# A change to a kernel

A Trainium2 kernel in Tile. Each change is traced through the code before it is run; then its result is given, and at the end why.

## The inputs

From the reference program:

~~~python
D_MODEL = 1024
BATCH = 1
SEQ = 256
DEPTH = 2
GRID_W = 64
CTX_LEN = 256
HEAD_DIM = 64
A_Q_HEADS = 16
A_KV_HEADS = 4
A_GROUP = A_Q_HEADS // A_KV_HEADS
WINDOW = 128
BLOCK = 128
B_HEADS = D_MODEL // (2 * HEAD_DIM)
N_EXPERTS = 16
N_GROUPS = 4
GROUP_SIZE = N_EXPERTS // N_GROUPS
TOP_K = 2
GROUP_SCORE_K = 2
D_EXPERT = D_MODEL // 2
ROPE_THETA = 10000.0
N_A_LAYERS = (DEPTH + 1) // 2
N_B_LAYERS = DEPTH // 2
DEEPNORM_ALPHA = (2 * DEPTH) ** 0.25
DEEPNORM_BETA = (8 * DEPTH) ** -0.25
LN_EPS = 1e-6
SUBLN_EPS = 1e-5
NEG_INF = -1e30
ATTN_SCALE = HEAD_DIM ** -0.5
kernel_name = "hybrid_swa_diffattn_sharedrouter_moe_dit"
F32 = jnp.float32
_drawn_inputs = setup_inputs
def setup_inputs(seed: int = 0) -> dict:
    key = jax.random.key(seed)
    ks = jax.random.split(key, 22)
    def nrm(k, shape, scale):
        return jax.random.normal(k, shape, F32) * scale
    D = D_MODEL
    qa = A_Q_HEADS * HEAD_DIM
    kva = A_KV_HEADS * HEAD_DIM
    dq = B_HEADS * 2 * HEAD_DIM
    return {
        "x": nrm(ks[0], (BATCH, SEQ, D), 1.0),
        "c": nrm(ks[1], (BATCH, D), 1.0),
        "ctx": nrm(ks[2], (BATCH, CTX_LEN, D), 1.0),
        "c_ctx": nrm(ks[3], (D,), 1.0),
        "w_ada": nrm(ks[4], (DEPTH, D, 6 * D), 0.5 * D ** -0.5),
        "b_ada": nrm(ks[5], (DEPTH, 6 * D), 0.02),
        "wqkv_a": nrm(ks[6], (N_A_LAYERS, D, qa + 2 * kva), D ** -0.5),
        "wo_a": nrm(ks[7], (N_A_LAYERS, qa, D), qa ** -0.5 * DEEPNORM_BETA),
        "sink_a": nrm(ks[8], (N_A_LAYERS, A_Q_HEADS), 0.5),
        "wqkv_b": nrm(ks[9], (N_B_LAYERS, D, 3 * dq), D ** -0.5),
        "wo_b": nrm(ks[10], (N_B_LAYERS, dq, D), dq ** -0.5 * DEEPNORM_BETA),
        "lambda_b": nrm(ks[11], (N_B_LAYERS, 4, HEAD_DIM), 0.1),
        "subln_b": 1.0 + nrm(ks[12], (N_B_LAYERS, 2 * HEAD_DIM), 0.02),
        "ln_attn_g": 1.0 + nrm(ks[13], (DEPTH, D), 0.02),
        "ln_attn_b": nrm(ks[14], (DEPTH, D), 0.02),
        "ln_ffn_g": 1.0 + nrm(ks[15], (DEPTH, D), 0.02),
        "ln_ffn_b": nrm(ks[16], (DEPTH, D), 0.02),
        "w_router": nrm(ks[17], (D, N_EXPERTS), D ** -0.5),
        "router_bias": nrm(ks[18], (N_EXPERTS,), 0.01),
        "w_gate": nrm(ks[19], (DEPTH, N_EXPERTS, D, D_EXPERT), D ** -0.5),
        "w_up": nrm(ks[20], (DEPTH, N_EXPERTS, D, D_EXPERT), D ** -0.5),
        "w_down": nrm(ks[21], (DEPTH, N_EXPERTS, D_EXPERT, D), D_EXPERT ** -0.5 * DEEPNORM_BETA),
    }
def setup_inputs(seed=0):
    import zlib
    import numpy as np
    out = dict(_drawn_inputs(seed))
    spreads = {}
    factors = {'b_ada': 3.048,
     'sink_a': 43.319,
     'lambda_b': 5.329,
     'subln_b': 113.424,
     'router_bias': 2.817}
    for name, (base, spread) in spreads.items():
        noise = np.random.default_rng([zlib.crc32(name.encode()), seed]).standard_normal(out[name].shape)
        drawn = base * np.exp(spread * noise) if base else spread * noise
        out[name] = __import__('jax').numpy.asarray(drawn.astype(out[name].dtype))
    for name, factor in factors.items():
        out[name] = (out[name] * factor).astype(out[name].dtype)
    return out
~~~

## The kernel

This version passes the check below. Parts that the changes do not touch are left out, as marked.

~~~python
import math
from contextlib import ExitStack
import concourse.bass as bass
import concourse.tile as tile
from concourse import mybir
from concourse.bass import ds
from concourse._compat import with_exitstack
FT = mybir.dt.float32
FR = mybir.dt.float32r
BF = mybir.dt.bfloat16
I32 = mybir.dt.int32
AF = mybir.ActivationFunctionType
OP = mybir.AluOpType
AX = mybir.AxisListType
D = 1024
NT = 4
ALPHA = 4.0 ** 0.25
LAM_INIT = 0.8 - 0.6 * math.exp(-0.3)
NEG = -1e30
BIG = 4096
SCALE = 0.125
C_ID, C_TRI, C_ONE, C_M0, C_M1 = 0, 128, 256, 384, 512
C_HALF = 642
C_V = 643
C_E512 = 651
C_L = 667
# ... lines 27 to 30 left out
C_COS = 956
C_SIN = 1084
C_LOW = 1212
C_QM2 = 1340
NCON = 1341
NPAR = 561
@with_exitstack
def backbone(ctx: ExitStack, tc: tile.TileContext, xin, cv, consts, params, w_ada, lnrows, wqkv_a, wo_a,
             wqkv_b, wo_b, w_gu, w_dn, out, dbg=None):
    nc = tc.nc
    RING, WMIX, WMOE, DEEP, EARLY = 5, 2, 2, 2, 1
    keep = ctx.enter_context(tc.tile_pool(name="keep", bufs=1))
    ring = ctx.enter_context(tc.tile_pool(name="ring", bufs=RING))
    psum = ctx.enter_context(tc.tile_pool(name="psum", bufs=2, space=bass.MemoryType.PSUM))
    small = ctx.enter_context(tc.tile_pool(name="small", bufs=4))
    BANKS = {"b": 6, "tp": 2}
    def bank(tag="b"):
        return psum.tile([128, 512], FT, tag=tag, name=tag, bufs=BANKS[tag])
    def after(i, first, reason, wait=True):
        kind = mybir.DependencyClass.Sync if wait else mybir.DependencyClass.NoSync
        tc.add_manual_dep(i.ins, first.ins.name, mybir.DependencyInfo(kind, mybir.DependencyReason.DATA), reason=reason)
    def show(name, ap):
        if dbg is not None and name in dbg:
            nc.gpsimd.dma_start(dbg[name], ap)
    stream = []
# ... lines 56 to 59 left out
    ORDER = [list(range(16)), [4 * g + i for i in (3, 2, 1, 0) for g in (3, 2, 1, 0)]]
    def experts(l):
        r = []
        for i, e in enumerate(ORDER[l]):
            r += [("gu", l, e, 0), ("gu", l, e, 1)]
            if i:
                r.append(("dn", l, ORDER[l][i - 1]))
        return r + [("dn", l, ORDER[l][15])]
# ... lines 68 to 73 left out
    ready = {}
    state = {"next": 0, "routed": False, "stop": 999, "behind": None}
    used, loads = {}, []
    pools = [[ring, RING, len(stream), None]]
    lent = {}
    def pump(most=99):
        while state["next"] < min(len(stream), state["stop"]) and most > 0:
            for p in pools:
                if p[1] and state["next"] < p[2]:
                    break
            else:
# ... lines 85 to 91 left out
            t = p[0].tile([128, 4096], FT, tag="w", name="w")[:, :src.shape[1]]
            if key[0] in ("gu", "dn") and key[1] == 1 and state["routed"]:
                e = key[2]
                if e not in used:
# ... lines 96 to 100 left out
            if state["behind"] is not None:
                tc.add_manual_dep(load.ins, state["behind"].ins.name,
                                  mybir.DependencyInfo(mybir.DependencyClass.Sync, mybir.DependencyReason.DATA),
                                  reason="more urgent transfers first")
                state["behind"] = None
            if len(loads) > DEEP:
                tc.add_manual_dep(load.ins, loads[-1 - DEEP].ins.name,
# ... lines 108 to 112 left out
    def weight(*key):
        return ready[key]
    def done(*key):
        del ready[key]
        lent.pop(key)[1] += 1
        pump()
    def widen(name, n, last):
        cm = tc.tile_pool(name=name, bufs=n, side="right")
        pools.append([cm.__enter__(), n, stream.index(last) + 1, cm])
        pump()
    def narrow():
        while len(pools) > 1:
            pools.pop()[3].__exit__(None, None, None)
    con = keep.tile([128, NCON], FT, name="con")
    hpools, opools = [tc.tile_pool(name="hpool0", bufs=1)], [tc.tile_pool(name="opool0", bufs=1)]
    H0, O0 = hpools[0].__enter__(), opools[0].__enter__()
    cvr = O0.tile([16, 128], FT, name="cvr", bufs=1)
    X = keep.tile([128, NT, D], FT, name="X")
    par = keep.tile([128, NPAR], FT, name="par")
# ... lines 132 to 152 left out
    mhalf = keep.tile([128, 1], FT, name="mhalf")
# ... lines 154 to 157 left out
    modc = keep.tile([128, 2, 2, 48], FT, name="modc")
    cst = O0.tile([128, 8, 32], FT, name="cst")
    nc.vector.memset(cst, 0.0)
    sl = O0.tile([16, 128], FT, name="sl", bufs=1)
# ... lines 162 to 167 left out
    lam = keep.tile([128, 8], FT, name="lam")
    lscr = O0.tile([128, 64], FT, name="lscr", bufs=1)
# ... lines 170 to 176 left out
    subg = keep.tile([128, 1], FT, name="subg")
    nc.vector.tensor_scalar(subg, colt[:, 128:129], 1.0 - LAM_INIT, None, op0=OP.mult)
    def ada(P, l, s):
# ... lines 180 to 186 left out
        tmp = P.tile([128, 512], FT, name="adat", bufs=1)
# ... lines 188 to 192 left out
        m = small.tile([128, 2, 4], FT, name="adam")
        nc.vector.tensor_reduce(m, p2.rearrange("p (j c r) -> p r j c", j=4, c=4)[:, 0:2], op=OP.add, axis=AX.X)
        nc.vector.tensor_add(modc[:, l, :, 4 * s:4 * s + 4], m, b[:, None, :].to_broadcast([128, 2, 4]))
    def mod_rows(P, l):
# ... lines 197 to 201 left out
        bt = small.tile([128, 2, 8], FT, name="bt", bufs=1)
# ... lines 203 to 207 left out
        mr = P.tile([96, 128], FT, name="mr", bufs=1)
        nc.vector.tensor_copy(mr, pt[:96, :128])
        nc.gpsimd.dma_start(modD[l], mr)
    def row_bcast(pool, l, v, z, name, eng=nc.gpsimd):
        t = pool.tile([128, D], FT, name=name, bufs=1)
        src = modD[l][48 * z + 8 * v:48 * z + 8 * v + 8, :].rearrange("a b -> (a b)")
        eng.dma_start(t, src[None, :].to_broadcast([128, D]))
        return t
    def mod_bcast(H, l, z):
        return [row_bcast(H, l, v, z, f"h{i}") for i, v in enumerate((2, 4, 3))]
    def first_rows(H, l):
        return mod_bcast(H, l, 0) + [ln_bcast(H, l, 0, "h3")]
    def features(H):
        t = [H.tile([128, D], FT, name=f"h{i}") for i in range(4)]
        return [t[c // 2][:, 512 * (c % 2):512 * (c % 2) + 512] for c in range(8)]
    def ln_bcast(pool, l, i, name, eng=nc.gpsimd):
        t = pool.tile([128, D], FT, name=name, bufs=1)
        eng.dma_start(t, lnrows[l, i:i + 1, :].to_broadcast([128, D]))
        return t
    def transposed(hT, c0, c1):
        for c in range(c0, c1):
            pt = bank("tp")
            for t in range(NT):
                nc.tensor.transpose(pt[:, 128 * t:128 * t + 128], X[:, t, 128 * c:128 * c + 128], ident)
            if c % 2:
                nc.vector.tensor_copy(hT[c], pt)
            else:
                nc.scalar.activation(hT[c], pt, AF.Copy)
    def halves(x, hi, lo):
        return (nc.scalar.activation(hi, x, AF.Copy),
                nc.vector.tensor_tensor(lo, x, hi.bitcast(FT), op=OP.subtract))
    def modulate(pool, H, xT, l, p0, p1, hi, lo):
        sc = small.tile([128, 2, 8], FT, name="sc1", bufs=2)
        nc.vector.tensor_scalar(sc[:, :, 2 * p0:2 * p1], modc[:, l, :, 8 + 2 * p0:8 + 2 * p1], 1.0, None, op0=OP.add)
        for p in range(p0, p1):
            h = pool.tile([128, 2, 512], FT, name="hm", bufs=2)
# ... lines 244 to 249 left out
            hi.append(pool.tile([128, 2, 512], FR, name=f"hi{p}", bufs=1))
            lo.append(H.tile([128, 2, 512], FR, name=f"h{p}", bufs=1))
            for i in range(2):
                halves(h[:, i, :], hi[p][:, i, :], lo[p][:, i, :])
    def project3(pool, ps, hi, lo, w, ts, k0=0, k1=8, between=None):
        steps = []
        for k in range(k0, k1):
            if between:
                between(k)
            wh = pool.tile([128, 512], FR, name="wh", bufs=2)
            wl = pool.tile([128, 512], FR, name="wl", bufs=2)
# ... lines 261 to 264 left out
            for t, p in zip(ts, ps):
                for j, wh, wl in steps:
                    for i, (x, y) in enumerate(((hi, wh), (lo, wh), (hi, wl))):
                        nc.tensor.matmul(p, x[j // 2][:, j % 2, 128 * t:128 * t + 128], y, start=j == 0 and i == 0,
                                         stop=j == 7 and i == 2)
            steps = []
    def rope(pool, ps, dst, t, nh, dup=1):
        cos = con[:, C_COS + 64 * t:C_COS + 64 * t + 64]
        sin = con[:, C_SIN + 64 * t:C_SIN + 64 * t + 64].rearrange("p (r b d) -> p r b d", r=2, b=2)
        t1 = pool.tile([128, 512], FT, name="rt1", bufs=2)
        t2 = pool.tile([128, 512], FT, name="rt2", bufs=1)
# ... lines 276 to 293 left out
    def rstd_of(var, eps, n, both=False):
        r = small.tile([128, n], FT, name="rstd")
        nc.vector.tensor_scalar(r, var, eps, None, op0=OP.add)
        r2 = small.tile([128, n], FT, name="rstd2")
        i = nc.gpsimd.tensor_tensor(r2, r, mhalf.to_broadcast([128, n]), op=OP.pow)
        return (r2, i) if both else r2
    def attention_a(A, H, qT):
        kk = [A.tile([128, 4, 512], FR, name=f"kk{i}", bufs=1) for i in range(2)]
        va = A.tile([128, NT, 256], FT, name="va", bufs=1)
        idr = A.tile([128, 128], FR, name="idr", bufs=1)
        nc.scalar.activation(idr, ident, AF.Copy)
        todo = list(rest)
        def next_ada(n=1):
            for _ in range(n):
                if todo:
                    _, l, s = todo.pop(0)
                    ada(A, l, s)
                    if s == 11:
                        mod_rows(A, l)
        with tc.tile_pool(name="proj", bufs=1) as P:
# ... lines 314 to 331 left out
            def keys(t):
                kd = qT[:, t, :256]
                ks = [P.tile([128, 512], FR, name="ks", bufs=2).rearrange("p (v a d) -> p v a d", v=4, a=2)
# ... lines 335 to 347 left out
            def between(s, k):
                if s == 0 and 0 < k < 5:
                    keys(k - 1)
                if k in (2, 4, 6):
                    next_ada()
# ... lines 353 to 363 left out
        with tc.tile_pool(name="core", bufs=1) as P:
            return heads_a(P, H, qT, kk, va, idr, next_ada, todo)
    def heads_a(P, H, qT, kk, va, idr, next_ada, todo):
        masks = P.tile([128, 3, 128], BF, name="masks", bufs=1)
        nc.vector.tensor_copy(masks[:, 0], ident)
        nc.vector.tensor_copy(masks[:, 1:3], con[:, C_M0:C_M0 + 256].rearrange("p (a b) -> p a b", a=2))
        def queries(c, t):
            qs = P.tile([128, 4, 2, 2, 64], FR, name="qs", bufs=1)
            qq = P.tile([128, 2, 4, 128], FR, name="qq", bufs=2)
# ... lines 373 to 384 left out
        class Unit:
            def __init__(self, n, qq, c, t, i):
                self.c, self.t, self.i, self.kv, self.qq = c, t, i, 2 * c + i, qq
                self.pr = [p[:, j, :] for p in [H.tile([128, 2, 512], FT, name=f"h{2 * (n % 2) + j}") for j in range(2)]
                           for j in range(2)]
                self.k0, self.nk = (0, 512) if t < 2 else (256, 256)
                self.mx = small.tile([128, 4], FT, name="mx")
                self.nm = small.tile([128, 4], FT, name="nm")
                self.dm = small.tile([128, 3, 4], FT, name="dm")
                self.pT = []
            def score(self, g):
                c, t, nk = self.c, self.t, self.nk
                ps = bank()
                for j in range(2):
                    nc.tensor.matmul(ps[:, :nk], self.qq[:, self.i, g],
                                     kk[j][:, self.kv, self.k0:self.k0 + nk], start=j == 0, stop=j == 1 and t > 1)
                if t < 2:
                    m0 = 128 - 128 * t
                    nc.tensor.matmul(ps[:, m0:m0 + 128], masks[:, 0], masks[:, 1 + t], start=False, stop=True)
                nc.vector.tensor_reduce(self.mx[:, g:g + 1], ps[:, :nk], op=OP.max, axis=AX.X)
                nm = self.nm[:, g:g + 1]
# ... lines 406 to 409 left out
            def sums(self):
                dm = self.dm
                nc.vector.tensor_sub(dm[:, 0], self.nm, nsink[:, 4 * self.kv:4 * self.kv + 4])
                nc.scalar.activation(dm[:, 1], dm[:, 0], AF.Exp)
                nc.vector.tensor_add(dm[:, 1], dm[:, 1], dm[:, 2])
                nc.vector.reciprocal(self.rp[:, self.i, :], dm[:, 1])
            def turn(self, kc):
                if kc >= self.nk // 128:
                    return
                pt = bank("tp")
                for g in range(4):
                    nc.tensor.transpose(pt[:, 128 * g:128 * g + 128], self.pr[g][:, 128 * kc:128 * kc + 128], ident)
                pT = P.tile([128, 512], FT, name="pT", bufs=8)
                if kc % 2:
                    nc.vector.tensor_copy(pT, pt)
                else:
                    nc.scalar.activation(pT, pt, AF.Copy)
                self.pT.append(pT)
        def denominators(u):
            rB = P.tile([128, 4, 2, 64], FT, name="rB", bufs=1)
            nc.gpsimd.tensor_copy(rB, u.rp.rearrange("p i g -> p g i")[:, :, :, None].to_broadcast([128, 4, 2, 64]))
            pr = bank("tp")
            for g in range(4):
                nc.tensor.transpose(pr[:, 128 * g:128 * g + 128], rB[:, g].rearrange("p i d -> p (i d)"), ident)
            rT = P.tile([128, 512], FT, name="rT", bufs=2)
            nc.scalar.activation(rT, pr, AF.Copy)
            return rT
        def values(us, rT):
            c, t = us[0].c, us[0].t
            po = bank()
            n = us[0].nk // 128
            for kc in range(n):
                for j in range(2):
                    kv = us[j].kv
                    nc.tensor.matmul(po[64 * j:64 * j + 64, :], va[:, us[0].k0 // 128 + kc, 64 * kv:64 * kv + 64],
                                     us[j].pT[kc], start=kc == 0, stop=kc == n - 1, tile_position=(0, 64 * j))
            nc.vector.tensor_mul(qT[:, 4 * c:4 * c + 4, 128 * t:128 * t + 128], po.rearrange("p (g q) -> p g q", g=4),
                                 rT.rearrange("p (g q) -> p g q", g=4))
# ... lines 448 to 451 left out
        for n, key in enumerate(order + [None]):
            u = Unit(n, qq, *key) if key else None
            if u and u.i == 0:
                rp = small.tile([128, 2, 4], FT, name="rp")
# ... lines 456 to 464 left out
            if u:
                u.sums()
            rT = denominators(prev) if prev and prev.i == 1 else None
            if n % 4 != 3:
                next_ada()
            if rT is not None:
                values((pair, prev), rT)
            if u and u.i == 0:
                ahead = queries(*order[n + 2][:2]) if n + 2 < len(order) else None
            elif u:
# ... lines 475 to 478 left out
    def attention_b(A, H, O, L, hi, lo, oT, ps):
        kT = A.tile([128, 8, 512], FT, name="kT", bufs=1)
        vb = A.tile([128, NT, D], FT, name="vb", bufs=1)
        with tc.tile_pool(name="projb", bufs=1) as P:
            for s in (2, 3, 4, 5, 0, 1):
# ... lines 484 to 488 left out
                for t in ts:
# ... lines 490 to 492 left out
                    q = P.tile([128, 512], FT, name="q", bufs=2)
# ... lines 494 to 504 left out
        with tc.tile_pool(name="coreb", bufs=1) as P:
            late = heads_b(P, O, L, kT, vb, oT)
        return rows, late
    def heads_b(P, O, L, kT, vb, oT):
        G = last_rows(P, 0, nc.sync)
        def update(j, behind):
            x = X[:, j // 4, 512 * (j // 2 % 2):512 * (j // 2 % 2) + 512]
            g = G[:, j % 2, 512 * (j // 2 % 2):512 * (j // 2 % 2) + 512]
            after(nc.gpsimd.tensor_tensor(x, x, g, op=OP.add if j % 2 else OP.mult), behind, "not urgent")
        qzs = [P.tile([128, 2, 128], FT, name=f"qz{i}", bufs=1) for i in range(4)]
        for qz in qzs:
# ... lines 516 to 518 left out
        class Unit:
            def __init__(self, n, t, h):
                self.t, self.h = t, h
                self.qz = qzs[n % 4]
                self.pr = L.tile([128, 2, 512], FT, name=f"lo{n % 4}")
                self.nm = small.tile([128, 2], FT, name="nmb")
                self.mx = small.tile([128, 2], FT, name="mxb")
                self.den = small.tile([128, 2], FT, name="denb")
# ... lines 527 to 529 left out
                if h % 4 == 0:
                    state["dd"] = small.tile([128, 4], FT, name="dd")
                self.dd = state["dd"]
            def score(self, m):
                ps = bank()
                nc.tensor.matmul(ps, self.qz[:, m, :], kT[:, self.h, :], start=True, stop=True)
                nc.vector.tensor_reduce(self.mx[:, m:m + 1], ps, op=OP.max, axis=AX.X)
                nc.vector.tensor_scalar(self.nm[:, m:m + 1], self.mx[:, m:m + 1], -SCALE, None, op0=OP.mult)
                nc.scalar.activation(self.pr[:, m, :], ps, AF.Exp, bias=self.nm[:, m:m + 1], scale=SCALE,
                                     accum_out=self.den[:, m:m + 1])
            def mixed(self):
                den, j = self.den, self.h % 4
                cf = small.tile([128, 2], FT, name="cfb")
                nc.vector.reciprocal(cf[:, 0:1], den[:, 1:2])
                nc.vector.reciprocal(self.dd[:, j:j + 1], den[:, 0:1])
                nc.vector.scalar_tensor_tensor(cf[:, 1:2], den[:, 0:1], cf[:, 0:1], nlam, op0=OP.mult, op1=OP.mult)
                return nc.vector.scalar_tensor_tensor(self.pr[:, 0, :], self.pr[:, 1, :], cf[:, 1:2], self.pr[:, 0, :],
                                                      op0=OP.mult, op1=OP.add)
            def turn(self):
                pt = bank("tp")
                for kc in range(4):
                    nc.tensor.transpose(pt[:, 128 * kc:128 * kc + 128], self.pr[:, 0, 128 * kc:128 * kc + 128], ident)
                self.aT = P.tile([128, 512], FT, name="aT", bufs=3)
                nc.scalar.activation(self.aT, pt, AF.Copy)
            def value(self):
                j = self.h % 4
                if j == 0:
                    state["po"] = bank()
                po = state["po"]
                for kc in range(4):
                    nc.tensor.matmul(po[:, 128 * j:128 * j + 128], self.aT[:, 128 * kc:128 * kc + 128],
                                     vb[:, kc, 128 * self.h:128 * self.h + 128], start=kc == 0, stop=kc == 3)
                return normed_heads(self, po) if j == 3 else None
        def normed_heads(u, po):
            t, s = u.t, u.h // 4
            od = O.tile([128, 4, 128], FT, name="od", bufs=2)
            nc.vector.tensor_tensor(od, po.rearrange("p (h d) -> p h d", h=4),
                                    u.dd[:, :, None].to_broadcast([128, 4, 128]), op=OP.mult)
            sq = P.tile([128, 128], FT, name="sq", bufs=1)
            ss = small.tile([128, 4], FT, name="ss")
            for j in range(4):
                nc.scalar.activation(sq, od[:, j, :], AF.Square, accum_out=ss[:, j:j + 1])
            ms = small.tile([128, 4], FT, name="ms")
            nc.vector.tensor_scalar(ms, ss, 1.0 / 128, None, op0=OP.mult)
            r = rstd_of(ms, 1e-5, 4)
            nc.gpsimd.tensor_mul(od, od, r[:, :, None].to_broadcast([128, 4, 128]))
            def rest():
                pt = bank("tp")
                for j in range(4):
                    nc.tensor.transpose(pt[:, 128 * j:128 * j + 128], od[:, j, :], ident)
                nc.scalar.activation(oT[:, 4 * s:4 * s + 4, 128 * t:128 * t + 128],
                                     pt.rearrange("p (j k) -> p j k", j=4), AF.Copy, scale=subg)
            return rest
        keys = [(t, h) for t in range(2) for h in range(8)]
        us, later = [], []
        for n in range(len(keys) + 3):
            if n < len(keys):
                us.append(Unit(n, *keys[n]))
                us[n].score(0)
            if 0 <= n - 2 < len(keys):
                us[n - 2].turn()
            if n < len(keys):
                us[n].score(1)
                i = us[n].mixed()
                if n > 3 and n < 12:
                    update(n - 4, i)
            if later and later[0][0] <= n:
                later.pop(0)[1]()
            if 0 <= n - 3 < len(keys):
                r = us[n - 3].value()
                if r:
                    later.append((n + 2, r))
        return [r for _, r in later]
    gates = [keep.tile([128, 2, NT], FT, name="gates")] * 2
    ixx = [keep.tile([128, 128], I32, name="ixx")] * 2
    ixy = [keep.tile([128, 128], I32, name="ixy")] * 2
    ixz = [keep.tile([128, 128], I32, name="ixz")] * 2
    nch = [keep.tile([128, 16], I32, name="nch")] * 2
    def mix_out(P, H, l, oT, name, nt, rows, late=()):
        w = [weight(name, n).rearrange("p (k n) -> p k n", k=8) for n in range(2)]
        g = rows[3]
        b = ln_bcast(P, l, 1, "lnb")
        R = Router(P, l, nt)
        stats = {}
        def attended(t):
            z = t // 2
            if t == 2:
                rows[:3] = mod_bcast(H, l, 1)
            st = small.tile([128, 2, 6], FT, name="bst")
            for n in range(2):
                ps = bank()
                for k in range(8):
                    nc.tensor.matmul(ps, oT[:, k, 128 * t:128 * t + 128], w[n][:, k, :], start=k == 0, stop=k == 7)
                    if k == 1:
                        R.flush()
                if t == 0 and n == 0:
                    for r in late:
                        r()
                if n:
                    if t == 0:
                        R.sums()
                    R.turn(t, 0)
                    if t:
                        R.choose(t - 1)
                elif t:
                    R.turn(t - 1, 1)
                    normalise(t - 1)
                tm = P.tile([128, 512], FT, name="tm", bufs=2)
                u = X[:, t, 512 * n:512 * n + 512]
                nc.vector.tensor_tensor(tm, ps, rows[0][:, 512 * n:512 * n + 512], op=OP.mult)
                i = nc.vector.scalar_tensor_tensor(u, u, ALPHA, tm, op0=OP.mult, op1=OP.add)
                nc.vector.bn_stats(st[:, n, :], u)
            if t and t < nt - 1:
                R.place(t - 1, i)
            if t == nt - 1:
                done(name, 0)
                done(name, 1)
            mv = small.tile([128, 2], FT, name="bmv")
            nc.vector.bn_aggr(mv, st.rearrange("p a b -> p (a b)"))
            r = rstd_of(mv[:, 1:2], 1e-6, 1)
            nm = small.tile([128, 1], FT, name="nmr")
            nc.vector.scalar_tensor_tensor(nm, mv[:, 0:1], -1.0, r, op0=OP.mult, op1=OP.mult)
            stats[t] = r, nm, rows[1], rows[2]
            return R.scaled(t, r, nm)
        def normalise(t):
            r, nm, a2, b2 = stats.pop(t)
            x = X[:, t, :]
            h2 = P.tile([128, D], FT, name="h2", bufs=2)
            dst = x2D[l][256 * t:256 * t + 256, :].rearrange("(p s) d -> p s d", s=2)
            if t < nt - 1:
                nc.scalar.activation(x, x, AF.Identity, scale=r, bias=nm)
            def rows2(eng, q, behind=None):
                i = eng.tensor_mul(h2[:, q], x[:, q], a2[:, q])
                if behind:
                    after(i, behind, "less urgent", False)
                eng.tensor_add(h2[:, q], h2[:, q], b2[:, q])
            if t < nt - 1:
                rows2(nc.vector, slice(0, 512))
                rows2(nc.gpsimd, slice(512, 1024))
                nc.scalar.dma_start(dst, h2.rearrange("p (s d) -> p s d", s=2))
                nc.gpsimd.tensor_mul(x, x, g)
                nc.gpsimd.tensor_add(x, x, b)
                return
            for n in range(2):
                q = slice(512 * n, 512 * n + 512)
                nc.scalar.activation(x[:, q], x[:, q], AF.Identity, scale=r, bias=nm)
            R.choose(t)
            rows2(nc.gpsimd, slice(0, 512))
            nc.scalar.dma_start(dst[:, 0], h2[:, :512])
            rows2(nc.gpsimd, slice(512, 768))
            rows2(nc.vector, slice(768, 1024), R.chose)
            nc.scalar.dma_start(dst[:, 1], h2[:, 512:])
        def last(t):
            x = X[:, t, :]
            after(nc.vector.tensor_mul(x, x, g), R.end, "less urgent", False)
            nc.vector.tensor_add(x, x, b)
        for t in range(nt):
            i = attended(t)
        R.turn(nt - 1, 1)
        R.flush()
        R.place(nt - 2, i)
        normalise(nt - 1)
        R.place(nt - 1)
        R.finish()
        last(nt - 1)
    class Router:
        def __init__(self, P, l, nt):
            self.P, self.l, self.nt = P, l, nt
            self.sel = P.tile([128, nt, 16], FT, name="r_sel", bufs=1)
            self.s = P.tile([128, nt, 16], FT, name="r_s", bufs=1)
            self.lists = bank()
            self.w = P.tile([128, nt // 2, 8, 32], FT, name="r_w", bufs=1)
            self.c = P.tile([128, nt // 2, 32], FT, name="r_c", bufs=1)
            self.off = {}
            self.pend = []
            self.turned = None
            for z in range(nt // 2):
                for i, c0 in enumerate((32, 24)):
                    nc.vector.tensor_mul(self.w[:, z, :, 16 * i:16 * i + 16], wr,
                                         modc[:, l, z, c0:c0 + 8, None].to_broadcast([128, 8, 16]))
            self.wk = P.tile([128, nt // 2, 32], FT, name="r_wk", bufs=1)
            nc.vector.tensor_reduce(self.wk, self.w.rearrange("p z k e -> p z e k"), op=OP.add, axis=AX.X)
        def sums(self):
            nz = self.nt // 2
            pc = bank()
            nc.tensor.matmul(pc[:, :32 * nz], ones, self.wk.rearrange("p z e -> p (z e)"), start=True, stop=True)
            nc.vector.tensor_copy(self.c, pc[:, :32 * nz].rearrange("p (z e) -> p z e", z=nz))
        def sm(self, shape, name, dt=FT, bufs=1):
            return self.P.tile([128] + shape, dt, name="r_" + name, bufs=bufs)
        def ranks(self, v, n, name):
            vj = v[:, :, None, :].to_broadcast([128, n, 4, 4])
            vi = v[:, :, :, None].to_broadcast([128, n, 4, 4])
            L = con[:, C_L:C_L + 16].rearrange("p (i j) -> p i j", i=4)
            c = self.sm([n, 4, 2, 4], name + "cp")
            nc.vector.tensor_tensor(c[:, :, :, 1], vj, vi, op=OP.is_equal)
            nc.vector.tensor_tensor(c[:, :, :, 0], vj, vi, op=OP.is_gt)
            nc.vector.tensor_tensor(c[:, :, :, 1], c[:, :, :, 1], L[:, None].to_broadcast([128, n, 4, 4]), op=OP.mult)
            r = self.sm([n, 4], name + "rk")
            nc.vector.tensor_reduce(r, c.rearrange("p n i a j -> p n i (a j)"), op=OP.add, axis=AX.X)
            return r
        def turn(self, t, n):
            z = t // 2
            hr = self.P.tile([128, 4, 128], FT, name="hr", bufs=2)
            pt = bank("tp")
            for j in range(4):
                self.turned = nc.tensor.transpose(pt[:, 128 * j:128 * j + 128],
                                                  X[:, t, 512 * n + 128 * j:512 * n + 128 * j + 128], ident)
            nc.scalar.activation(hr, pt.rearrange("p (j k) -> p j k", j=4), AF.Copy)
            def logits():
                if n == 0:
                    self.pl = bank()
                pl = self.pl
                for j in range(4):
                    self.logit = nc.tensor.matmul(pl[:, :16], hr[:, j, :], self.w[:, z, 4 * n + j, 0:16],
                                                  start=n == 0 and j == 0, stop=n == 1 and j == 3)
                if n:
                    r, o = self.off.pop(t)
                    nc.vector.scalar_tensor_tensor(self.s[:, t], pl[:, :16], r, o, op0=OP.mult, op1=OP.add)
                    nc.scalar.activation(self.s[:, t], self.s[:, t], AF.Sigmoid)
            self.pend.append(logits)
        def flush(self):
            while self.pend:
                self.pend.pop(0)()
        def scaled(self, t, r, nm):
            z = t // 2
            o = self.sm([16], "off", bufs=2)
            i = nc.vector.scalar_tensor_tensor(o, self.c[:, z, 0:16], nm, self.c[:, z, 16:32], op0=OP.mult, op1=OP.add)
            self.off[t] = r, o
            return i
        def choose(self, t):
            sm = self.sm
            s = self.s[:, t, :]
            bi = sm([16], "b")
            nc.vector.tensor_add(bi, s, rb)
            bg = bi.rearrange("p (g i) -> p g i", i=4)
            rk = self.ranks(bg, 4, "e")
            bm = sm([4, 4], "bm")
            nc.vector.scalar_tensor_tensor(bm, rk, 1.5, bg, op0=OP.is_lt, op1=OP.mult)
            gs = sm([1, 4], "gs")
            nc.vector.tensor_reduce(gs[:, 0], bm, op=OP.add, axis=AX.X)
            gr = self.ranks(gs, 1, "g")
            gsel = sm([4], "gsel")
            nc.vector.tensor_scalar(gsel, gr[:, 0], 0.5, None, op0=OP.is_lt)
            gb = gsel[:, :, None].to_broadcast([128, 4, 4])
            sel = self.sel
            nc.vector.scalar_tensor_tensor(sel[:, t].rearrange("p (g i) -> p g i", i=4), rk, 1.5, gb,
                                           op0=OP.is_lt, op1=OP.mult)
            selk = sm([2, 16], "selk")
            for k in range(2):
                self.chose = nc.vector.scalar_tensor_tensor(selk[:, k].rearrange("p (g i) -> p g i", i=4), rk, float(k), gb,
                                               op0=OP.is_equal, op1=OP.mult)
            self.chosen = selk
        def place(self, t, behind=None):
            sm, sel, selk = self.sm, self.sel, self.chosen
            pos = bank()
            i = nc.tensor.matmul(pos[:, :16], ident, con[:, C_E512:C_E512 + 16], start=True, stop=False)
            after(i, self.logit if t == self.nt - 1 else self.turned, "more urgent", False)
            for u in range(t):
                nc.tensor.matmul(pos[:, :16], ones, sel[:, u, :], start=False, stop=False)
            nc.tensor.matmul(pos[:, :16], tri, sel[:, t, :], start=False, stop=True)
            aw = sm([2, 16], "aw")
            i = nc.vector.tensor_mul(aw, selk, pos[:, None, :16].to_broadcast([128, 2, 16]))
            if behind:
                after(i, behind, "less urgent", False)
            ai = sm([2], "ai", I32)
            with nc.allow_low_precision("whole numbers below 8192"):
                nc.vector.tensor_reduce(ai, aw, op=OP.add, axis=AX.X)
            rc = sm([2, 2], "rc", I32)
            nc.vector.tensor_scalar(rc[:, 0], ai, 6, None, op0=OP.arith_shift_right)
            nc.vector.tensor_scalar(rc[:, 1], ai, 63, None, op0=OP.bitwise_and)
            rcf = sm([2, 2], "rcf")
            nc.vector.tensor_copy(rcf, rc)
            for k in range(2):
                oh = sm([2, 128], "oh", bufs=2)
                nc.vector.tensor_scalar(oh[:, 0], con[:, C_I64:C_I64 + 128], rcf[:, 1, k:k + 1], None, op0=OP.is_equal)
                v = C_V + 2 * t + k
                self.lastop = nc.vector.tensor_scalar(oh[:, 1], con[:, C_I128:C_I128 + 128], rcf[:, 0, k:k + 1],
                                                      con[:, v:v + 1], op0=OP.is_equal, op1=OP.mult)
                i = nc.tensor.matmul(self.lists[:, :128], oh[:, 0], oh[:, 1], start=t == 0 and k == 0,
                                     stop=t == self.nt - 1 and k == 1)
                after(i, self.logit, "more urgent", False)
            if t < self.nt - 1:
                self.weights(t, selk)
            self.last = t, selk
        def weights(self, t, selk):
            sm = self.sm
            sw = sm([2, 16], "sw")
            after(nc.vector.tensor_mul(sw, selk, self.s[:, None, t, :].to_broadcast([128, 2, 16])), self.lastop,
                  "more urgent", False)
            sk = sm([2], "sk")
            nc.vector.tensor_reduce(sk, sw, op=OP.add, axis=AX.X)
            den = sm([1], "den")
            nc.vector.tensor_add(den, sk[:, 0:1], sk[:, 1:2])
            nc.vector.reciprocal(den, den)
            nc.vector.tensor_scalar(gates[self.l][:, :, t], sk, den, None, op0=OP.mult)
        def finish(self):
            l, nt = self.l, self.nt
            pl = self.lists[:, :128]
            nc.vector.tensor_scalar(ixy[l], pl, con[:, C_HM1:C_HM1 + 1], None, op0=OP.add)
            ix = nc.vector.tensor_scalar(ixx[l], ixy[l], 0xffff - 1024, None, op0=OP.bitwise_and)
            pcount = bank()
            for t in range(nt):
                i = nc.tensor.matmul(pcount[:, :16], ones, self.sel[:, t, :], start=t == 0, stop=t == nt - 1)
                after(i, self.logit, "more urgent", False)
            cnt = self.sm([16], "cnt")
            after(nc.vector.tensor_copy(cnt, pcount[:, :16]), self.lastop, "more urgent", False)
            cc = self.sm([16, 16], "cc", bufs=1)
            nc.vector.tensor_tensor(cc, cnt[:, :, None].to_broadcast([128, 16, 16]),
                                    con[:, None, C_C32:C_C32 + 16].to_broadcast([128, 16, 16]), op=OP.is_gt)
            with nc.allow_low_precision("whole numbers up to 16"):
                after(nc.vector.tensor_reduce(nch[l], cc, op=OP.add, axis=AX.X), ix, "more urgent", False)
            pls = self.sm([128], "pls", bufs=1)
            nc.vector.tensor_copy(pls, pl)
            pz = bank()
            nc.tensor.matmul(pz[:, :128], con[:, C_LOW:C_LOW + 128], pls, start=True, stop=True)
            self.end = nc.vector.tensor_scalar(ixz[l], pz[:, :128], 2.0, con[:, C_QM2:C_QM2 + 1], op0=OP.mult, op1=OP.add)
            self.weights(*self.last)
    def moe(P, H, l):
        ntok = 512 // (l + 1)
        N0, N1, AHEAD0, AHEAD1 = 4, 3, 3, 2
        order = ORDER[l]
        bufs = [None] * 8
        for i in range(4):
            b = H.tile([128, D], FT, name=f"h{i}")
            bufs[i], bufs[4 + i] = b[:, :512], b[:, 512:]
        scat = []
        def gather(dst, ix):
            nc.gpsimd.indirect_dma_start(
                out=dst, out_offset=None, in_=x2D[l], in_offset=bass.IndirectOffsetOnAxis(ap=ix, axis=0),
                bounds_check=2 * ntok - 1, oob_is_err=False)
        def load_x(xg, xT):
            px = bank("tp")
            for kk in range(4):
                nc.tensor.transpose(px[:, 128 * kk:128 * kk + 128], xg[:, 128 * kk:128 * kk + 128], ident)
            nc.vector.tensor_copy(xT, px.rearrange("p (k s) -> p k s", k=4))
        def act(ph, sg, n):
            nc.scalar.activation(sg[:, :n], ph[:, 0:n], AF.Silu)
            nc.vector.tensor_mul(sg[:, :n], ph[:, n:2 * n], sg[:, :n])
        def gate_up(ph, xT, wg, sg, between=None):
            for hf in range(2):
                w = wg[hf].rearrange("p (k f n) -> p k f n", k=4, f=2)
                for kk in range(4):
                    for f in range(2):
                        nc.tensor.matmul(ph[64 * f:64 * f + 64, :], xT[:, kk, 64 * hf:64 * hf + 64], w[:, kk, f, :],
                                         start=hf == 0 and kk == 0, stop=hf == 1 and kk == 3, tile_position=(0, 64 * f))
                if between and hf == 0:
                    between()
            act(ph, sg, 256)
        def turn(hh, hT, n=2):
            pt = bank("tp")
            for j in range(n):
                nc.tensor.transpose(pt[:, 128 * j:128 * j + 128], hh[:, 128 * j:128 * j + 128], ident)
            nc.vector.tensor_copy(hT[:, :128 * n], pt[:, :128 * n])
        def scatter(y, dst, ix, inside=False):
            i = nc.gpsimd.indirect_dma_start(
                out=dst, out_offset=bass.IndirectOffsetOnAxis(ap=ix, axis=0), in_=y, in_offset=None,
                bounds_check=dst.shape[0] - 1, oob_is_err=False)
            if not inside:
                for j in scat:
                    tc.declare_no_dep(i.ins, j.ins, reason="every row has one writer")
                scat.append(i)
        def down(py, hT, wd, ix, y, inside=False):
            w = wd.rearrange("p (j d) -> p j d", j=4)
            for f in range(2):
                for j in range(2):
                    for dh in range(2):
                        nc.tensor.matmul(py[64 * dh:64 * dh + 64, :], hT[:, 128 * j + 64 * f:128 * j + 64 * f + 64],
                                         w[:, 2 * f + j, 512 * dh:512 * dh + 512], start=f == 0 and j == 0,
                                         stop=f == 1 and j == 1, tile_position=(0, 64 * dh))
            nc.vector.tensor_copy(y, py)
            scatter(y, yD[l], ix, inside)
        def gate_up32(ph, xT, wg, sg, between=None):
            for hf in range(2):
                w = wg[hf].rearrange("p (k f g b n) -> p k f b g n", k=4, f=2, g=2, b=2)
                for kk in range(4):
                    for f in range(4):
                        nc.tensor.matmul(ph[32 * f:32 * f + 32, :256].rearrange("p (g n) -> p g n", g=2),
                                         xT[:, kk, 64 * hf:64 * hf + 32], w[:, kk, f // 2, f % 2],
                                         start=hf == 0 and kk == 0, stop=hf == 1 and kk == 3, tile_position=(0, 32 * f))
                if between and hf == 0:
                    between()
            act(ph, sg, 128)
        def down32(py, hT, wd, ix, y):
            w = wd.rearrange("p (j d) -> p j d", j=4)
            for f in range(4):
                for q in range(4):
                    nc.tensor.matmul(py[32 * q:32 * q + 32, :256], hT[:, 32 * f:32 * f + 32],
                                     w[:, f, 256 * q:256 * q + 256], start=f == 0, stop=f == 3, tile_position=(0, 32 * q))
            nc.vector.tensor_copy(y[:, :256], py[:, :256])
            scatter(y[:, :256], yD[l].rearrange("r (h d) -> (r h) d", h=2), ix)
        def col(ix, e, c):
            return ix[:, 8 * e + c:8 * e + c + 1]
        def fetch(i, c):
            if i < 16:
                gather(bufs[N0 + i % N1 if c else i % N0], col(ixx[l], order[i], c))
# ... lines 925 to 929 left out
        xT0 = [P.tile([128, 4, 128], FT, name="xT", bufs=2)]
        load_x(bufs[0], xT0[0])
        x1 = P.tile([128, 4, 128], FT, name="x1", bufs=1)
        hT0 = P.tile([128, 256], FT, name="hT0", bufs=1)
        hT1 = P.tile([128, 256], FT, name="hT1", bufs=1)
        sg0 = P.tile([128, 256], FT, name="sg0", bufs=1)
        y1 = P.tile([128, 512], FT, name="y1", bufs=1)
        b2 = [bufs[7], P.tile([128, 512], FT, name="xg8", bufs=1)]
# ... lines 938 to 940 left out
        def first(i):
# ... lines 942 to 944 left out
            if i < 15:
                xT0[0] = P.tile([128, 4, 128], FT, name="xT", bufs=2)
            sg1[i] = P.tile([128, 256], FT, name="sg1", bufs=2)
            p0, p1 = bank(), bank()
            def last():
                if i:
                    turn(sg0, hT0)
            def ahead():
                if i < 15:
                    load_x(bufs[(i + 1) % N0], xT0[0])
            def far():
# ... lines 956 to 959 left out
                with tc.If(n[i] > 5) as five:
# ... lines 961 to 963 left out
                    with tc.If(n[i] > 6):
                        with tc.For_i(3, (n[i] + 1) // 2, 1) as c:
                            ic = P.tile([128, 2], I32, name="ic", bufs=1)
# ... lines 967 to 977 left out
            def both():
                last()
                load_x(bufs[N0 + i % N1], x1)
# ... lines 981 to 1007 left out
        def second(i):
            e = order[i]
            wd = weight("dn", l, e)
            y0 = P.tile([128, 512], FT, name="y", bufs=2)
# ... lines 1012 to 1031 left out
        def count(i):
            n[i] = nc.values_load(nch[l][0:1, order[i]:order[i] + 1], min_val=0, max_val=16)
# ... lines 1034 to 1051 left out
    def gain2(mr, G, z, behind=None):
        first = None
        for h in range(2):
            pg = bank()
            for j in range(4):
# ... lines 1057 to 1059 left out
                if behind:
                    after(i, behind, "less urgent")
                first = first or i
            nc.scalar.activation(G[:, z, 512 * h:512 * h + 512], pg, AF.Copy)
        return first
    def last_rows(pool, l, eng):
        G = pool.tile([128, 2, D], FT, name="rows2", bufs=1)
        for i in range(2):
            eng.dma_start(G[:, i], lnrows[l, 2 + i:3 + i, :].to_broadcast([128, D]))
        return G
    class Combine:
        def __init__(self, P, l, nt):
            self.P, self.l, self.pows = P, l, {}
            mr = P.tile([96, 128], FT, name="mr", bufs=1)
            nc.sync.dma_start(mr, modD[l])
            self.G = P.tile([128, nt // 2, D], FT, name="G2", bufs=1)
            self.first = gain2(mr, self.G, 0)
            self.dg = P.tile([128, nt, 2, 128], FT, name="dg", bufs=1)
            for t in range(nt):
                for k in range(2):
                    i = nc.gpsimd.tensor_mul(self.dg[:, t, k], ident, gates[l][:, k, t:t + 1].to_broadcast([128, 128]))
                    after(i, self.first, "after the experts")
            if nt > 2:
                gain2(mr, self.G, 1, i)
            self.Y = []
            for t in range(nt):
                Y = P.tile([128, 2, D], FT, name="Y", bufs=min(nt, 3))
# ... lines 1087 to 1089 left out
        def tile(self, t):
            Y, g2 = self.Y[t], self.G[:, t // 2]
            st = small.tile([128, 2, 6], FT, name="bst")
            for q in range(2):
                c = slice(512 * q, 512 * q + 512)
                ps = bank()
                for k in range(2):
                    nc.tensor.matmul(ps, self.dg[:, t, k], Y[:, k, c], start=k == 0, stop=k == 1)
                tm = self.P.tile([128, 512], FT, name="tm", bufs=2)
                nc.vector.tensor_mul(tm, ps, g2[:, c])
                u = X[:, t, c]
                nc.vector.scalar_tensor_tensor(u, u, ALPHA, tm, op0=OP.mult, op1=OP.add)
                nc.vector.bn_stats(st[:, q, :], u)
            mv = small.tile([128, 2], FT, name="bmv")
            nc.vector.bn_aggr(mv, st.rearrange("p a b -> p (a b)"))
            r, p = rstd_of(mv[:, 1:2], 1e-6, 1, True)
            self.pows[t] = p
            nm = small.tile([128, 1], FT, name="nmr")
            nc.vector.scalar_tensor_tensor(nm, mv[:, 0:1], -1.0, r, op0=OP.mult, op1=OP.mult)
            x = X[:, t, :]
            nc.scalar.activation(x, x, AF.Identity, scale=r, bias=nm)
    def combine(P, hi, lo):
        cm = P.tile([128, 2, 2, 8], FT, name="cm", bufs=1)
        sc = P.tile([128, 2, 8], FT, name="sc", bufs=1)
# ... lines 1114 to 1118 left out
        W = [ring.tile([128, 8, 512], FR, tag="w", name="wfr") for _ in range(2)]
        pools[0][1] -= 2
        w = weight("qkvb", 2).rearrange("p (k n) -> p k n", k=8)
        C = Combine(P, 0, NT)
        state["stop"], state["behind"] = 999, C.last
        for k in range(8):
            i = halves(w[:, k, :], W[0][:, k], W[1][:, k])[0]
            after(i, C.first, "after the experts")
        done("qkvb", 2)
        def pair(z, p0=0, p1=4):
            for p in range(p0, p1):
# ... lines 1130 to 1135 left out
                hm = P.tile([128, 2, 256], FT, name="hm", bufs=2)
# ... lines 1137 to 1149 left out
        def product(z, k0=0, k1=8):
            if k0 == 0:
                ps.extend([bank() for _ in range(2)])
            for k in range(k0, k1):
                for t in range(2):
                    q = slice(256 * z + 128 * t, 256 * z + 128 * t + 128)
                    for i, (x, y) in enumerate(((hi, W[0]), (lo, W[0]), (hi, W[1]))):
                        nc.tensor.matmul(ps[2 * z + t], x[k // 2][:, k % 2, q], y[:, k], start=k == 0 and i == 0,
                                         stop=k == 7 and i == 2)
        C.tile(0)
        C.tile(1)
        pair(0)
        C.tile(2)
        C.tile(3)
# ... lines 1164 to 1173 left out
    def final(P):
        C = Combine(P, 1, 2)
        G = last_rows(P, 1, nc.sync)
        C.tile(0)
        C.tile(1)
        for t in range(2):
            for q in range(2):
                c = slice(512 * q, 512 * q + 512)
                x = X[:, t, c]
                eng = nc.gpsimd if t == 0 and q else nc.vector
                i = eng.tensor_mul(x, x, G[:, 0, c])
                if eng is nc.gpsimd:
                    after(i, C.pows[1], "more urgent")
                eng.tensor_add(x, x, G[:, 1, c])
                (nc.scalar if q else nc.sync).dma_start(out[128 * t:128 * t + 128, c], x)
    H = H0
    oT = O0.tile([128, 8, 512], FT, name="oT")
    with tc.tile_pool(name="atta", bufs=1) as P:
# ... lines 1192 to 1194 left out
    with tc.tile_pool(name="mixa", bufs=1) as P:
# ... lines 1196 to 1203 left out
    with tc.tile_pool(name="moe0", bufs=1) as P:
        moe(P, H, 0)
    narrow()
    with tc.tile_pool(name="opool1", bufs=1) as O:
        with tc.tile_pool(name="lpool1", bufs=1) as L:
            hi = [H.tile([128, 2, 512], FR, name=f"h{p}") for p in range(4)]
            lo = [L.tile([128, 2, 512], FR, name=f"lo{p}") for p in range(4)]
            with tc.tile_pool(name="comb0", bufs=1) as P:
                ps = combine(P, hi, lo)
            show("x2", X)
            oT = O.tile([128, 8, 256], FT, name="oT1")
            with tc.tile_pool(name="attb", bufs=1, reuse_waits="tile") as P:
                rows, late = attention_b(P, H, O, L, hi, lo, oT, ps)
        widen("wide2", WMIX, ("dn", 1, ORDER[1][15]))
        with tc.tile_pool(name="mixb", bufs=1) as P:
# ... lines 1219 to 1222 left out
    with tc.tile_pool(name="moe1", bufs=1) as P:
        moe(P, H, 1)
    narrow()
    with tc.tile_pool(name="comb1", bufs=1) as P:
# ... lines 1227 to 1262 left out
    def slices(w):
        k, n = w.shape
        return w.reshape(k // 128, 128, n // 512, 512).transpose(2, 1, 0, 3).reshape(n // 512, 128, 4096)
    def rows(v):
        return np.broadcast_to(v.reshape(1, -1), (128, v.size))
# ... lines 1268 to 1288 left out
def kernel(**inputs):
    import numpy as np
    import concourse.bacc as bacc
    from concourse.bass_utils import run_bass_kernel_spmd
    arrays = _layout(**{n: np.asarray(v) for n, v in inputs.items()})
    nc = bacc.Bacc("TRN2", target_bir_lowering=False, num_devices=1)
    args = [nc.dram_tensor("in_" + n, a.shape, mybir.dt.from_np(a.dtype), kind="ExternalInput").ap() for n, a in arrays.items()]
    out = nc.dram_tensor("out", (256, 1024), FT, kind="ExternalOutput").ap()
    with tile.TileContext(nc) as tc:
        backbone(tc, *args, out)
    r = run_bass_kernel_spmd(nc, [{"in_" + n: a for n, a in arrays.items()}], core_ids=[0])
    return r.results[0]["out"].reshape(1, 256, 1024)
~~~

## The check

Each version is built for the chip and then run in the instruction-level simulator with its race detector on. The run must end, and the outputs must be finite and agree with the reference within bounds. A version can fail by a data race, a semaphore race, a deadlock, NaN or inf, wrong values, a read of memory that it has not written, or a refusal by the build. The simulator fills memory that was never written with NaN and refuses most reads of bytes that still belong to an earlier tile. Tile gives a tile its slot at its first write; tiles of one tag take their slots in the order in which the code first writes them, while other ready work may be reordered; a deadlock over slots is found when the kernel is built.

## Change 1, to the kernel above

~~~diff
--- before.py
+++ after.py
@@ -618,10 +618,14 @@
             st = small.tile([128, 2, 6], FT, name="bst")
             for n in range(2):
                 ps = bank()
+                if n and t:
+                    R.choose(t - 1)
                 for k in range(8):
                     nc.tensor.matmul(ps, oT[:, k, 128 * t:128 * t + 128], w[n][:, k, :], start=k == 0, stop=k == 7)
                     if k == 1:
                         R.flush()
+                    if n and t and k == 7:
+                        R.place(t - 1)
                 if t == 0 and n == 0:
                     for r in late:
                         r()
@@ -629,8 +633,6 @@
                     if t == 0:
                         R.sums()
                     R.turn(t, 0)
-                    if t:
-                        R.choose(t - 1)
                 elif t:
                     R.turn(t - 1, 1)
                     normalise(t - 1)
@@ -639,8 +641,6 @@
                 nc.vector.tensor_tensor(tm, ps, rows[0][:, 512 * n:512 * n + 512], op=OP.mult)
                 i = nc.vector.scalar_tensor_tensor(u, u, ALPHA, tm, op0=OP.mult, op1=OP.add)
                 nc.vector.bn_stats(st[:, n, :], u)
-            if t and t < nt - 1:
-                R.place(t - 1, i)
             if t == nt - 1:
                 done(name, 0)
                 done(name, 1)
@@ -687,7 +687,6 @@
             i = attended(t)
         R.turn(nt - 1, 1)
         R.flush()
-        R.place(nt - 2, i)
         normalise(nt - 1)
         R.place(nt - 1)
         R.finish()
@@ -807,7 +806,6 @@
                                                       con[:, v:v + 1], op0=OP.is_equal, op1=OP.mult)
                 i = nc.tensor.matmul(self.lists[:, :128], oh[:, 0], oh[:, 1], start=t == 0 and k == 0,
                                      stop=t == self.nt - 1 and k == 1)
-                after(i, self.logit, "more urgent", False)
             if t < self.nt - 1:
                 self.weights(t, selk)
             self.last = t, selk
@@ -830,7 +828,6 @@
             pcount = bank()
             for t in range(nt):
                 i = nc.tensor.matmul(pcount[:, :16], ones, self.sel[:, t, :], start=t == 0, stop=t == nt - 1)
-                after(i, self.logit, "more urgent", False)
             cnt = self.sm([16], "cnt")
             after(nc.vector.tensor_copy(cnt, pcount[:, :16]), self.lastop, "more urgent", False)
             cc = self.sm([16, 16], "cc", bufs=1)
~~~

### Trace

1. Hunks in order.
 - Hunk 1 (`attended`): `R.choose(t - 1)` now stands before the k loop for n=1. `R.place(t - 1)` stands after the k=7 matmul of n=1, with no `behind`. Touched: `self.s`, `sel`, `selk`, `pos` from tag "b", and `self.lists`.
 - Hunk 2: the old `R.choose(t - 1)` after `R.turn(t, 0)` goes.
 - Hunk 3: `R.place(t - 1, i)` at the end of `attended` goes.
 - Hunk 4: `R.place(nt - 2, i)` after the last flush goes.
 - Hunks 5 and 6: the NoSync edges from the `lists` and `pcount` matmuls to `self.logit` go.

2. Who writes what `choose` reads? It begins with `s = self.s[:, t, :]` and `nc.vector.tensor_add(bi, s, rb)`. The printed writers of `self.s` are both in `logits()`, under `if n:`: the `scalar_tensor_tensor(self.s[:, t], pl[:, :16], r, o, ...)` and the Sigmoid on the same slice. `__init__` of Router only creates `self.s = P.tile([128, nt, 16], ...)`, with no memset. So slice t is written only when the closure from `turn(t, 1)` runs, and closures run only in `flush()`.

3. First trip, t=0. At n=0, k=1 the flush finds `pend` empty. At n=1 the new `if n and t` is false, k=1 flushes nothing, then `R.sums()` and `R.turn(0, 0)` queue logits(0,0). `R.scaled(0, ...)` sets `off[0]`. Nothing has written `self.s`.

4. Trip t=1, n=0. At k=1 the flush runs logits(0,0): it takes `self.pl = bank()` and issues four matmuls with `stop=False`. Since n is 0 there, `if n:` is skipped and `self.s` stays unwritten. After the loop, `R.turn(1 - 1, 1)` queues logits(0,1), and `normalise(0)` runs. `normalise` calls `R.choose` only for the last t, and it adds no write of `self.s`.

5. Trip t=1, n=1. Question: has logits(0,1) run when `choose(0)` is traced? The new order is `ps = bank()`, `R.choose(0)`, then the k loop with `if k == 1: R.flush()`. logits(0,1) is still in `pend`. So `tensor_add(bi, s, rb)` reads `self.s[:, 0, :]`, 16 floats per partition, before any instruction in the program has written one byte of that tile. Previously `R.choose(t - 1)` followed the k loop, so the k=1 flush came first; the move loses that.

6. Can the scheduler mend this by reordering? Dependencies follow the traced program order: the read comes first, and the later Sigmoid becomes a write after a read, which must wait for `choose(0)`. No read-after-write edge from the Sigmoid to the add can exist. The fault is therefore on every schedule, not a chance of timing.

7. Middle and last trips. At t=2, n=1, `choose(1)` reads `self.s[:, 1, :]`, whose writer logits(1,1) is again in `pend` until k=1. For nt=4, t=3 repeats it with slice 2. Slice 3 is in order: `R.turn(nt - 1, 1)`, `R.flush()`, then `normalise(nt - 1)` calls `R.choose(3)`. Three of the four slices are read early in layer 0.

8. Does `place(t - 1)` at k=7 break anything? It comes after the flush, uses `selk` from the `choose` just issued, and opens `pos = bank()` and `self.lists`. These are other tiles than `ps`, and two live tiles never share a bank, so their `start` flags cannot clear one another's bits. `self.turned` is set by `turn(t-1, 1)`, so `after(i, ... self.turned ...)` has a target.

9. Are the removed edges needed for data? They were `after(..., "more urgent", False)`, i.e. NoSync edges, which set an order and add no wait. `lists` still needs `oh`, and `pcount` needs `sel`; both are tile dependencies that Tile records itself. `lastop` is set in `place` before `weights` uses it. For the last t, `place(3)` still precedes `finish()`. No fault here.

10. Weighing. The only fault is the read of `self.s[:, t-1]` before its writer. It is met first at t=1 of the first mixing stage. The bytes are either the simulator's NaN fill or those of an earlier tile in that SBUF space, whose read is refused; both are reads of memory not written under that tile. NaN spreading into the routing would only be a consequence, and a builder refusal at a tile read before its first write is a lesser possibility. The forecast is a failure by reading unwritten memory.

Verdict before the run: it reads memory that it has not written, or goes out of bounds (chance of passing: 3 in 100).

### Result

The version read memory that it had not written, or went out of bounds.

~~~text
RuntimeError: Attempt to read data for sbuf tensor r_s_2486 (id: 375) accessed memory that's potentially conflicting with
  - kk0_134 (line 301, id: 28)
~~~

## Trying a fix

Step 5 found it, and step 10 the refusal: tensor r_s_2486 (id 375) is `self.s`, read by `choose(t - 1)` before any write, while its bytes still belong to kk0_134 (id 28), the `kk` tile made on line 301. The choice must follow the n=1 flush.

~~~diff
--- before.py
+++ after.py
@@ -619,10 +619,10 @@
             for n in range(2):
                 ps = bank()
-                if n and t:
-                    R.choose(t - 1)
                 for k in range(8):
                     nc.tensor.matmul(ps, oT[:, k, 128 * t:128 * t + 128], w[n][:, k, :], start=k == 0, stop=k == 7)
                     if k == 1:
                         R.flush()
+                        if n and t:
+                            R.choose(t - 1)
                     if n and t and k == 7:
                         R.place(t - 1)
~~~

At n=1, k=1 the flush traces logits(t-1, 1), so the Sigmoid writes the slice before `choose` reads it, and `place` at k=7 still finds its `selk`. The earlier `pos` shares tag "b" with `lists`, `pl` and the two `ps` tiles, five of six banks. The removed edges only set order, with no wait. What remains is a slot deadlock under the new order, which the counts make unlikely. Chance of passing: 90 in 100.

The patched version passed the check.

The run confirms that `choose` placed after the n=1 flush cures the fault, on the simulator only, since the patched version was not run on a chip. No edge is added. The patch gives up only the place before the k loop; `choose` still stands earlier than before the change, and `place` stays at k=7. The removed edges passed with the rest, but no run tested them alone. The printed code shows no other place to mend.

## Why change 1 failed

The deciding rule, that most reads of bytes which still belong to an earlier tile are refused, comes from the check's description. Before the change these lines were protected because `choose` was called after the k loop, and so after its flush. A chip would be harmed too (not run): in this code's order `choose` takes the routing choice from leftover bytes, and the Sigmoid comes later.

The trace in hindsight. The forecast was right. Step 5 decided it, and steps 2 to 4 supply the writers of `self.s` and show that nothing traced earlier writes it. The recount for nt=4 agrees with step 7: three slices are read too early, and slice 3 follows the flush after the loop.

Step 10 left open whether the bytes were NaN fill or an earlier tile's; the message shows an earlier tile's. It also settles that the build did not refuse first. The patched version keeps the `place` call at k=7 and leaves the removed edges out, and it passed, in agreement with steps 8 and 9.

To carry over. When a call moves across a loop that flushes deferred closures, find which closure writes the tile the call reads, and check that the flush which runs it is still traced before the call.
